# A change to a kernel

A Trainium2 kernel in raw Bass. Each change is traced through the code before it is run; then its result is given, and at the end why.

## The inputs

From the reference program:

~~~python
D_MODEL = 1024
BATCH = 1
SEQ = 512
DEPTH = 2
CHUNK = 64
SB_HEADS = 4
SB_HEAD_DIM = 64
SB_BLOCK = 128
GDN_HEADS = 4
GDN_HEAD_DIM = 128
GDN_CONV = 4
SC_WIDTH = 256
SC_CONV = 3
D_FF = 2816
PLE_DIM = 256
LN_EPS = 1e-5
NORM_EPS = 1e-6
ALPHA = (2 * DEPTH) ** 0.25
BETA = (8 * DEPTH) ** -0.25
SB_WIDTH = SB_HEADS * SB_HEAD_DIM
GDN_WIDTH = GDN_HEADS * GDN_HEAD_DIM
MIX_WIDTH = SB_WIDTH + GDN_WIDTH + SC_WIDTH
OFF_SB = 3 * SB_WIDTH
OFF_GDN_QKV = OFF_SB + 3 * GDN_WIDTH
OFF_GDN_Z = OFF_GDN_QKV + GDN_WIDTH
OFF_GDN_A = OFF_GDN_Z + GDN_HEADS
OFF_GDN_B = OFF_GDN_A + GDN_HEADS
IN_COLS = OFF_GDN_B + 3 * SC_WIDTH
HEAD_DIM = 128
N_MEM_TOK = 256
MEM_HEADS = 4
MEM_W = MEM_HEADS * HEAD_DIM
A_GROUPS = ((128, 1), (512, 4), (2048, 16))
N_A_GROUPS = len(A_GROUPS)
A_HEADS = 8
A_W = A_HEADS * HEAD_DIM
B_Q_HEADS = 8
B_KV_HEADS = 2
B_GROUP = B_Q_HEADS // B_KV_HEADS
B_W = B_Q_HEADS * HEAD_DIM
B_KV_W = B_KV_HEADS * HEAD_DIM
MIX_W = A_W
BRANCH_W = MIX_W + MEM_W
def setup_inputs(seed=0):
    out = dict(first_inputs(seed))
    for name, value in second_inputs(seed + 1).items():
        if name != "x":
            out[name + "_2"] = value
    return out
def setup_inputs(seed=0):
    import zlib
    import numpy as np
    out = dict(_drawn_inputs(seed))
    spreads = {}
    factors = {'gdn_norm_w': 8.0,
     'ple_b_gate': 8.0,
     'norm_g_2': 8.0,
     'mem_norm_g_2': 8.0,
     'mem_qn_g_2': 8.0,
     'mem_kn_g_2': 8.0,
     'qn_a_2': 8.0,
     'kn_a_2': 8.0,
     'qn_b_2': 8.0,
     'kn_b_2': 8.0}
    for name, (base, spread) in spreads.items():
        noise = np.random.default_rng([zlib.crc32(name.encode()), seed]).standard_normal(out[name].shape)
        drawn = base * np.exp(spread * noise) if base else spread * noise
        out[name] = __import__('jax').numpy.asarray(drawn.astype(out[name].dtype))
    for name, factor in factors.items():
        out[name] = (out[name] * factor).astype(out[name].dtype)
    return out
~~~

## The kernel

This version passes the check below. Parts that the changes do not touch are left out, as marked.

~~~python
from collections import namedtuple
from contextlib import ExitStack, contextmanager
import numpy as np
import concourse.bass as bass
from concourse import mybir
P = 128
S = 512
D = 1024
DC = D // P
DEPTH = 2
FF = 2816
FFC = FF // P
# ... lines 13 to 18 left out
RING = 4
UNIT = 1024
MIX_TILES = 28
N_MEM = 256
# ... lines 23 to 50 left out
M_ONES, M_IDENT, M_UPPER, M_SUFFIX, M_DIAG, M_LEVEL = range(6)
# ... lines 52 to 56 left out
class Link:
    def __init__(self, eng, sem):
        self.eng, self.sem, self.n = eng, sem, 0
    def __call__(self, ins):
        ins.then_inc(self.sem, 1)
        self.n = self.n + 1
        self.eng.wait_ge(self.sem, self.n)
# ... lines 64 to 86 left out
def build(nc, T):
    g = Chip()
    with ExitStack() as ctx:
# ... lines 90 to 100 left out
        g.Y, _ = place("Y", (P, DC, S), F32)
        g.XH, _ = place("x_hi", (P, DC, S), F32R)
        g.XL, _ = place("x_lo", (P, DC, S), F32R)
        g.T, _ = place("T", (P, 7, S), F32)
        g.vec, _ = place("vec", (P, N_VEC), F32)
# ... lines 106 to 112 left out
        def over(name, shape, dt, kib):
            t, off = place(name, shape, dt, arena + kib * 1024)
            assert off + int(np.prod(shape[1:])) * (2 if dt == BF16 else 4) <= end, name
            return t
# ... lines 117 to 137 left out
        g.VV = over("v_tok", (P, 3, 4, S), F32, 0)
        g.QR = over("qk", (P, 2, 6, S), F32, 24)
        g.O = over("o", (P, 12, S), F32, 48)
# ... lines 141 to 146 stand in the diff
        g.MEM = over("mem", (P, DC, N_MEM), F32, 48)
        g.MH = over("mem_hi", (P, DC, N_MEM), F32R, 56)
        g.ML = over("mem_lo", (P, DC, N_MEM), F32R, 64)
        g.MK = over("mem_k", (P, 4, N_MEM), F32, 48)
# ... lines 151 to 154 left out
        g.BK = over("b_k", (P, 2, S), F32, 4)
        g.BQ = over("b_q", (P, 8, S), F32, 8)
        g.ps = ctx.enter_context(nc.psum_tensor("ps", [P, 8, S], F32))
# ... lines 158 to 164 stand in the diff
            ab_t gates_in gates_out g_done gcol_mm gcol_done ug_done gb_mm eg_done kd_in kd_out egc_done
            dec_in dec_out kk_mm m_done kt_done kd_done vt_done vb_done c_done xmat_done xcopy_done ymat_done
            e_done qdec_done ks_done r_done vn_mm vn_done o_mm o_copied ds_mm s_done osq_done oss_mm osr_done
            memhi_done memlo_done qraw_done qsq_done qss_mm qrs_done qk_done vcopy_done
            s_mm smax_done p_done pn_done pt_mm ptc_done o_mm2 o_done gate_done silu_g_done gout_done ohi_done olo_done
            rms_done""".split()
        g.s = namedtuple("Semaphores", names)(*(ctx.enter_context(nc.semaphore(n)) for n in names))
        g.raw_landed = [ctx.enter_context(nc.semaphore(f"raw_landed{i}")) for i in range(RING)]
        block = ctx.enter_context(nc.Block())
        block.sync(lambda sp: sync_program(nc, sp, g, T))
# ... lines 175 to 186 left out
    u0, r0 = BASE["AB"][i], R_MEM[i]
# ... lines 188 to 201 left out
    for half in range(2):
# ... lines 203 to 262 left out
ATT_WIDTH = {"mem": N_MEM, "a": 768, "b": S}
# ... lines 264 to 271 left out
SB_START, SB_STEP = 7, 4
# ... lines 273 to 278 left out
def sb_head(v, lag):
    h, rest = divmod(v - SB_START - lag, SB_STEP)
    return h if rest == 0 and 0 <= h < HEADS else None
SB_OFF = (0, 512, 1024, 896)
# ... lines 283 to 302 stand in the diff
        src = w[u, :, :]
        if wait is not None:
            sp.wait_ge(s.lo_ready, wait)
# ... lines 306 to 311 stand in the diff
            sp.wait_ge(s.lo_ready, i * RING + (k - RING + 1))
            sp.dma_start(g.raw[:, k, :], src).then_inc(g.raw_landed[k], 16)
    for u in range(N_UNITS // RING * RING, N_UNITS):
        load(u % RING, u, u - RING + 1)
    for j in range(DC):
        sp.wait_ge(s.y_done, 72 + j + 1)
        sp.dma_start(T["out"][:, j, :], g.Y[:, j, :]).then_inc(s.out_landed, 16)
    sp.wait_ge(s.out_landed, 16 * DC)
def pool_program(nc, pool, g, T):
    s = g.s
    def low(k, ready):
        pool.wait_ge(s.hi_ready, ready)
        pool.tensor_tensor(g.wl[:, k, :], g.raw[:, k, :], g.wh[:, k, :], ALU.subtract).then_inc(s.lo_ready, 1)
    def low_many(u0, u1):
        u = u0
        while u < u1:
            loops = (u1 - u) // RING if u % RING == 0 else 0
            if loops > 1:
                with pool.Fori(u // RING, u // RING + loops) as i:
                    for k in range(RING):
                        low(k, i * RING + (k + 1))
# ... lines 333 to 347 left out
def act_program(nc, act, g, T):
    s, ps, flat = g.s, g.ps, g.flat
    link = Link(act, s.act_link)
    fn = nc.scalar.activation
    eps_ffn, eps_ln, eps_rms, one = (g.small[:, 15, k:k + 1] for k in range(4))
    def vec(name, k, n=1):
        return g.vec[:, VEC[name][0] + k:VEC[name][0] + k + n]
    def log_exp_tables():
        act.preload_act_table_set("natural_log_exp_and_others")
    def hi(u0, i=0):
        k = u0 % RING
        if u0 >= N_UNITS:
            return
        act.wait_ge(g.raw_landed[k], i * 16 + 16 * (u0 // RING + 1))
        if u0 >= RING:
            act.wait_ge(s.unit_done, i * RING + (u0 - RING + 1))
        fn(g.wh[:, k, :], g.raw[:, k, :], ACT.Copy).then_inc(s.hi_ready, 1)
    def hi_many(u0, n):
        loops = n // RING
        if loops > 1:
            with act.Fori(0, loops) as i:
                for k in range(RING):
                    hi(u0 + RING + k, i)
        else:
            loops = 0
        for k in range(loops * RING, n):
# ... lines 374 to 380 stand in the diff
        fn(out, out, ACT.Exp, scale=-0.5).then_inc(sem, 1)
# ... lines 382 to 391 stand in the diff
            act.wait_ge(s.norm_done, 8 * n + j + 1)
            fn(g.Y[:, j, :], g.Y[:, j, :], ACT.Identity, scale=vec("ln_g", 8 * n + j),
               bias=vec("ln_b", 8 * n + j)).then_inc(s.x_done, 1)
            act.wait_ge(s.x_done, 8 * n + j + 1)
            if n < 7:
                fn(g.XH[:, j, :], g.Y[:, j, :], ACT.Copy).then_inc(s.xhi_done, 1)
            else:
                square(X_TURN[0], j, g.Y[:, j, :])
                if j in (2, 4, 6):
                    hi(BASE["A"] + 4 + j // 2)
    def ffn(c, n):
        u0, v0 = BASE[f"in{c}"], BASE[f"out{c}"]
        act.preload_act_table(ACT.Silu)
        with act.Fori(0, FFC // 2) as i:
            for k in range(2):
                act.wait_ge(s.unit_done, i * 4 + (u0 + 2 * k + 1))
                fn(g.T[:, 4 + k, :], ps[:, k, :], ACT.Silu).then_inc(s.silu_done, 1)
                hi(u0 + 2 * k + 4, i)
                act.wait_ge(s.gated_done, i * 2 + (FFC * c + k + 1))
                hi(u0 + 2 * k + 5, i)
        hi_many(v0, FFC // 2)
        hi(v0 + FFC // 2 + 4)
# ... lines 414 to 426 stand in the diff
            if c == 3:
                act.dma_start(g.MEM[:, :, :], T["mem_t"]).then_inc(s.arena_landed, 16)
# ... lines 429 to 431 left out
    def mix_hi(m, k, chunk, src):
        fn(g.XH[:, chunk, :], src, ACT.Copy).then_inc(s.mixhi_done, 1)
    def mixer(m):
        u0 = BASE[f"mix{m}"]
        for v in range(29):
            for t in qk_tiles(v):
                if t >= 3:
                    act.wait_ge(s.qkn_done, 8 * m + t - 2)
                fn(g.T[:, 4 + t % 3, :], g.CV[:, t, :], ACT.Square).then_inc(s.qksq_done, 1)
            hi(u0 + v + 4)
            for t in qk_tiles(v):
                r = g.T[:, 4 + t % 3, :]
                act.wait_ge(s.ss_done, 8 * m + t + 1)
                inv_sqrt(r, ps[:, t % 3, :], 1.0, eps_rms, s.ssr_done)
# ... lines 446 to 460 left out
            if h is not None:
                sp = g.SP[:, h % 2, :]
# ... lines 463 to 467 left out
                fn(sp, sp, ACT.Ln, bias=one).then_inc(s.ln_done, 1)
# ... lines 469 to 472 left out
            if v == SB_START + 3:
# ... lines 474 to 478 left out
                fn(g.small[:, 8, 0:4], vec("a_log", 4 * m, 4), ACT.Exp).then_inc(s.gates_out, 1)
# ... lines 480 to 499 left out
        for e in range(m * (STEPS - NT), (m + 1) * (STEPS - NT)):
# ... lines 501 to 504 left out
            fn(g.XS[:, j % 2, :], ps[:, j % NT, :], ACT.Copy).then_inc(s.xcopy_done, 1)
        log_exp_tables()
        for n in range(NT + 2):
            if n < NT:
# ... lines 509 to 512 left out
                fn(g.VN[:, :], ps[:, 1, :], ACT.Copy).then_inc(s.vn_done, 1)
                act.wait_ge(s.o_mm, 4 * m + n + 1)
                fn(o, ps[:, 2, :].rearrange("p (h q) -> p h q", h=4), ACT.Copy).then_inc(s.o_copied, 1)
                act.wait_ge(s.o_copied, 4 * m + n + 1)
                fn(g.T[:, n, :].rearrange("p (h q) -> p h q", h=4), o, ACT.Square).then_inc(s.osq_done, 1)
            if 1 <= n <= NT:
                act.wait_ge(s.oss_mm, 4 * m + n)
                inv_sqrt(g.T[:, n - 1, :], ps[:, 4, :], 1.0 / P, eps_rms, s.osr_done)
            if n >= 2:
                cols = slice((n - 2) * P, (n - 1) * P)
                act.wait_ge(s.mixsrc_done, 6 * m + 2 + n - 1)
                fn(g.XH[:, 2:6, cols], g.CV[:, 0:4, cols], ACT.Copy).then_inc(s.mixhi_done, 1)
        n, v0 = mixer_norm(m), BASE[f"mixout{m}"]
# ... lines 526 to 546 stand in the diff
                act.wait_ge(s.y_done, 8 * n + j - 1)
            fn(g.T[:, 4 + j % 2, :], ps[:, 4 + j % 4, :], ACT.Sigmoid, bias=vec("ple_b", 8 * l + j))\
                .then_inc(s.sig_done, 1)
# ... lines 550 to 556 stand in the diff
        if r >= 2:
            act.wait_ge(s.qss_mm, r - 1)
        fn(g.T[:, r % 2, 0:width], src, ACT.Square).then_inc(s.qsq_done, 1)
    def qk_rstd(r, width=S):
# ... lines 561 to 563 left out
        inv_sqrt(g.RS[:, r % 2, 0:width], ps[:, 2, 0:width], 1.0 / P, eps_rms, s.qrs_done)
    flat_t = g.T[:, :, :].rearrange("p a b -> p (a b)")
    def group(op):
        e0, n, k = op
        if 1 <= k <= n:
# ... lines 569 to 573 left out
            fn(flat_t[:, 2560:2560 + width], flat[:, 6 * S:6 * S + width], ACT.Copy).then_inc(s.ptc_done, 1)
        if k < n:
# ... lines 576 to 582 left out
            src = buf if kind == "a" else ps[:, 4 + e % 2, 0:width]
            fn(buf, src, ACT.Exp, scale=SCALE, bias=g.small[:, 9, e % 2:e % 2 + 1],
# ... lines 585 to 599 stand in the diff
            for j in range(DC):
                act.wait_ge(s.y_done, 64 + j + 1)
                square(X_TURN[1], j, g.Y[:, j, :])
            for v in range(4):
                hi(u0 + v + 4)
# ... lines 605 to 611 stand in the diff
        for t in range(4, 6):
            hi(u0 + t + 4)
    def attend(i):
# ... lines 615 to 619 left out
        for op in PLANS[i]:
            if not isinstance(op, Unit):
                item(op)
            else:
                for mid in op.mid:
                    item(mid)
                hi(op.u + 4)
                if op.kind == "gate":
# ... lines 628 to 630 left out
                    fn(g.G[:, op.t, :], ps[:, op.t % 2, :], ACT.Copy).then_inc(s.gate_done, 1)
                elif op.r is not None:
                    qk_square(op.r, normed(g, op.r), N_MEM if op.kind == "mem_k" else S)
    def tail(i):
        u0 = BASE["AB"][i] + (U_A, U_B)[i] - 12
        act.preload_act_table(ACT.Silu)
        act.wait_ge(s.gate_done, 12 * i + 12)
        for t in range(13):
# ... lines 639 to 642 left out
            if t >= 1:
                act.wait_ge(s.gout_done, 12 * i + t)
                fn(g.OH[:, t - 1, :], g.O[:, t - 1, :], ACT.Copy).then_inc(s.ohi_done, 1)
            if t >= 6 and t % 2 == 0:
                hi(u0 + t // 2 - 3 + 4)
        if i == 0:
            act.wait_ge(s.olo_done, 12)
            act.dma_start(g.MEM[:, :, :], T["mem_t"]).then_inc(s.arena_landed, 16)
            act.dma_start(g.ROPE[:, :, :], T["rope_b"]).then_inc(s.arena_landed, 16)
        for v in range(4, 12):
            if i == 0 and v == 6:
                act.wait_ge(s.arena_landed, 16 * ARENA_LANDED[1])
                memory_squares(1)
            if i == 0 and v == 8:
# ... lines 657 to 667 stand in the diff
        ffn(2 * l, 4 * l)
        mixer(l)
# ... lines 670 to 675 left out
def dve_program(nc, dve, g, T):
    s, ps, flat = g.s, g.ps, g.flat
    link = Link(dve, s.dve_link)
    v = nc.vector
    ones, ident, upper = g.mat[:, M_ONES, :], g.mat[:, M_IDENT, :], g.mat[:, M_UPPER, :]
    def vec(name, k, n=1):
        return g.vec[:, VEC[name][0] + k:VEC[name][0] + k + n]
# ... lines 683 to 686 left out
    def over_cols(k, n):
        return g.small[:, k, 4 * n:4 * n + 4].unsqueeze(2).broadcast_to([P, 4, P])
# ... lines 689 to 708 stand in the diff
    def norm(n):
        mean, var = g.T[:, 4, :], g.T[:, 6, :]
        def after(j):
            if n < 7:
# ... lines 713 to 729 stand in the diff
    def ffn(c, n):
        u0, v0 = BASE[f"in{c}"], BASE[f"out{c}"]
        with dve.Fori(0, FFC // 2) as i:
            for k in range(2):
# ... lines 734 to 741 left out
                v.tensor_tensor(g.HL[:, j, :].rearrange("p a n -> p (a n)"), g.T[:, 6, :],
                                g.HH[:, j, :].rearrange("p a n -> p (a n)"), ALU.subtract).then_inc(s.hlo_done, 1)
# ... lines 744 to 756 stand in the diff
        v.tensor_tensor(g.XL[:, chunk, :], src, g.XH[:, chunk, :], ALU.subtract).then_inc(s.mixlo_done, 1)
    def mixer(m):
        u0 = BASE[f"mix{m}"]
        def convolve(t, src):
            def tap(d):
                return vec("conv", 48 * m + 12 * (3 - d) + t)
            link(v.tensor_scalar(g.CV[:, t, :], src, tap(0), None, ALU.mult))
            for d in (1, 2, 3):
                ins = v.scalar_tensor_tensor(out=g.CV[:, t, d:S], in0=src[:, 0:S - d], scalar=tap(d),
                                             in1=g.CV[:, t, d:S], op0=ALU.mult, op1=ALU.add)
# ... lines 767 to 769 left out
        def short_conv(t):
            c, h, b = (g.PR[:, 10 + 3 * t + k, :] for k in range(3))
            def tap(d):
                return vec("sconv", 6 * m + 2 * (2 - d) + t)
# ... lines 774 to 780 left out
        def decays(n):
# ... lines 782 to 784 left out
            v.tensor_tensor(g.small[:, 6, 4 * n:4 * n + 4], heads(ps[:, 0, :])[:, :, P - 1],
                            g.small[:, 5, 4 * n:4 * n + 4], ALU.subtract).then_inc(s.kd_in, 1)
# ... lines 787 to 796 left out
        for w in range(29):
            dve.wait_ge(s.unit_done, u0 + w + 1)
            src = ps[:, mix_bank(w), :]
            if w == 0:
                v.tensor_copy(g.AB[0:8, :], src[0:8, :]).then_inc(s.proj_evac, 1)
            elif V_CONV <= w < V_SC:
                convolve(w - V_CONV, src)
            else:
                k = w - V_SB + 4 if w < V_CONV else w - V_SC + 10 if w < V_Z else w - V_Z
                v.tensor_copy(g.PR[:, k, :], src).then_inc(s.proj_evac, 1)
# ... lines 807 to 824 left out
            if h is not None:
                sp = g.SP[:, h % 2, :]
# ... lines 827 to 835 left out
            if w == SB_START + 4:
                dve.wait_ge(s.gates_out, m + 1)
                ga, sp, gg, beta = (g.small[:, k, :] for k in (0, 2, 3, 4))
# ... lines 839 to 841 left out
                v.tensor_scalar(gg, sp, -1.0, None, ALU.mult).then_inc(s.g_done, 1)
# ... lines 843 to 884 left out
        for j in range(STEPS):
# ... lines 886 to 895 left out
            else:
                bank = 4 + 2 * (k % 2)
# ... lines 898 to 901 left out
                v.tensor_tensor(g.E[:, k, :], g.E[:, k, :], ps[:, bank, :], ALU.subtract).then_inc(s.e_done, 1)
# ... lines 903 to 916 left out
        for n in range(NT):
# ... lines 918 to 923 left out
            else:
                dve.wait_ge(s.ks_done, 3 * m + n)
                link(v.tensor_tensor(heads(g.TM[:, :]), heads(ps[:, 0, :]), over_cols(7, n), ALU.mult))
                v.tensor_tensor(heads(g.RT[:, :]), g.CV[:, 8:12, cols], heads(g.TM[:, :]), ALU.subtract)\
                    .then_inc(s.r_done, 1)
            gated(n)
            if n < NT - 1:
# ... lines 931 to 933 left out
                else:
# ... lines 935 to 937 left out
                    v.tensor_tensor(g.ST[:, :], g.ST[:, :], ps[:, 3, :], ALU.add).then_inc(s.s_done, 1)
                dve.wait_ge(s.s_done, 3 * m + n + 1)
        gated(NT)
# ... lines 941 to 989 stand in the diff
    def qk_apply(r, x, gain, width=S, rope=None):
        dve.wait_ge(s.qrs_done, r + 1)
        ins = v.scalar_tensor_tensor(out=x, in0=x, scalar=gain, in1=g.RS[:, r % 2, 0:width], op0=ALU.mult,
                                     op1=ALU.mult)
        if rope is not None:
# ... lines 995 to 1004 left out
            ins = v.tensor_tensor(x[0:n, :], x[0:n, :], swap, ALU.add)
# ... lines 1006 to 1012 left out
    def group(op):
        e0, n, k = op
        e = e0 + k
        if k < n:
# ... lines 1017 to 1021 left out
            if kind == "a":
                dve.wait_ge(s.pt_mm, e - 1)
                link(v.tensor_tensor(buf[:, 0:S], flat[:, 4 * S:5 * S], g.MASK[:, c * S:(c + 1) * S], ALU.add))
                link(v.tensor_tensor(buf[:, S:768], flat[:, 5 * S:5 * S + 256], g.MASK[:, 4 * S:4 * S + 256], ALU.add))
# ... lines 1026 to 1034 left out
            v.tensor_scalar(buf, buf, den, None, ALU.mult).then_inc(s.pn_done, 1)
    def memory(i):
        u0, (kb, vb) = BASE["AB"][i], MEM_BANK[i]
# ... lines 1038 to 1044 stand in the diff
        for t in range(2):
            v.tensor_copy(g.MV[:, t, :], ps[:, vb + t, :]).then_inc(s.vcopy_done, 1)
    def norm_tile(r, width):
        x = normed(g, r)
        if r % 56 < 8:
            i = r // 56
            qk_apply(r, x, vec("mem_k" if width == N_MEM else "mem_q", i), width)
        elif r < R_MEM[1]:
            t = (r - R_A) % 6
            qk_apply(r, x, vec("kn_a" if t % 2 else "qn_a", t // 2), rope=32)
        else:
            qk_apply(r, x, vec("kn_b" if r < R_B + 2 else "qn_b", 0), rope=P)
    def attend(i):
# ... lines 1058 to 1063 left out
        for op in PLANS[i]:
            if not isinstance(op, Unit):
                item(op)
            else:
# ... lines 1068 to 1079 left out
                elif op.r is not None:
                    qk_raw(op.r, op.u, normed(g, op.r), op.r % 2, N_MEM if op.kind == "mem_k" else S)
    def tail(i):
        u0 = BASE["AB"][i] + (U_A, U_B)[i] - 12
        for t in range(13):
# ... lines 1085 to 1089 left out
            if t >= 1:
                dve.wait_ge(s.ohi_done, 12 * i + t)
                v.tensor_tensor(g.OL[:, t - 1, :], g.O[:, t - 1, :], g.OH[:, t - 1, :], ALU.subtract)\
# ... lines 1093 to 1098 stand in the diff
                v.tensor_tensor(g.Y[:, j, :], g.Y[:, j, :], ps[:, j, :], ALU.add).then_inc(s.y_done, 1)
    v.memset(g.small[:, 15, 0:1], 4 * LN_EPS).then_inc(s.gated_done, 1)
    v.memset(g.small[:, 15, 1:2], LN_EPS).then_inc(s.consts_done, 1)
# ... lines 1102 to 1104 left out
    dve.wait_ge(s.x_landed, 16)
# ... lines 1106 to 1116 left out
def pe_program(nc, pe, g, T):
    s, ps, flat = g.s, g.ps, g.flat
    mm = nc.tensor.matmul
    ones, ident = g.mat[:, M_ONES, :], g.mat[:, M_IDENT, :]
    def weight(u):
        return g.wh[:, u % RING, :], g.wl[:, u % RING, :]
    def tile(u0, i, out, xh, xl, mid=()):
        wh, wl = weight(u0)
        pe.wait_ge(s.lo_ready, i * RING + (u0 + 1))
        for kc in range(DC):
            if kc == DC // 2:
                for op in mid:
                    item(op)
            c = slice(kc * P, (kc + 1) * P)
            mm(out, wh[:, c], xh[:, kc, :], start=kc == 0, stop=False)
            mm(out, wh[:, c], xl[:, kc, :], start=False, stop=False)
            ins = mm(out, wl[:, c], xh[:, kc, :], start=False, stop=kc == DC - 1)
        ins.then_inc(s.unit_done, 1)
    def first_tiles(q, u0, outs):
        pe.wait_ge(s.lo_ready, u0 + len(outs))
        for kc in range(DC):
            pe.wait_ge(s.xlo_done, 8 * q + kc + 1)
            c = slice(kc * P, (kc + 1) * P)
            for t, out in enumerate(outs):
                wh, wl = weight(u0 + t)
                mm(out, wh[:, c], g.XH[:, kc, :], start=kc == 0, stop=False)
                mm(out, wh[:, c], g.XL[:, kc, :], start=False, stop=False)
                ins = mm(out, wl[:, c], g.XH[:, kc, :], start=False, stop=kc == DC - 1)
                if kc == DC - 1:
                    ins.then_inc(s.unit_done, 1)
    def out_phase(v0, chunks, hi, lo, ready, halves=2):
        per = chunks // 2
        for half in range(halves):
            u0 = v0 + per * half
            def unit(k, i, first, last):
                u = u0 + k
                wh, wl = weight(u)
                pe.wait_ge(s.lo_ready, i * RING + (u + 1))
# ... lines 1155 to 1170 left out
            loops = (per - 2) // RING
            if loops > 1:
                with pe.Fori(0, loops) as i:
                    for k in range(RING):
# ... lines 1175 to 1177 left out
            for k in range(1 + RING * loops, per):
                unit(k, 0, False, k == per - 1)
    def out_tiles(u0):
        for q in range(4 * FFC):
# ... lines 1182 to 1187 left out
            mm(out, wh[:, c], g.HL[:, kc, :], start=False, stop=False)
            ins = mm(out, wl[:, c], g.HH[:, kc, :], start=False, stop=kc == FFC - 1)
# ... lines 1190 to 1205 stand in the diff
            for k in range(2):
                tile(u0 + 2 * k, i, ps[:, k, :], g.XH, g.XL)
                tile(u0 + 2 * k + 1, i, ps[:, 2 + k, :], g.XH, g.XL)
# ... lines 1209 to 1211 left out
        out_phase(v0, FFC, g.HH, g.HL, lambda k, half, i: pe.wait_ge(s.hlo_done, i * 8 + (FFC * c + 2 * k + 2)), 1)
        out_tiles(v0 + FFC // 2)
        stats(n)
    def mixer(m):
        u0 = BASE[f"mix{m}"]
        first_tiles(mixer_norm(m), u0, [ps[:, b, :] for b in range(4)])
        for v in range(4, 29):
            bank = mix_bank(v)
            last = [w for w in range(v) if mix_bank(w) == bank]
            if last:
                pe.wait_ge(s.proj_evac, 29 * m + last[-1] + 1)
            if bank in (4, 5) and v < V_CONV + 3:
                pe.wait_ge(s.sbv_copied, m + 1)
            tile(u0 + v, 0, ps[:, bank, :], g.XH, g.XL)
# ... lines 1226 to 1265 left out
            for t in qk_tiles(v):
# ... lines 1267 to 1271 left out
                mm(ps[:, t % 3, :], ones, g.T[:, 4 + t % 3, :], start=True, stop=True).then_inc(s.ss_done, 1)
# ... lines 1273 to 1277 left out
            if v >= V_DECAY:
# ... lines 1279 to 1286 left out
                mm(ps[:, 0, :], ones, g.T[:, n, :], start=True, stop=True).then_inc(s.gb_mm, 1)
# ... lines 1288 to 1347 left out
        def output_sum(n):
# ... lines 1349 to 1351 left out
            mm(ps[:, 4, :], ones, g.T[:, n, :], start=True, stop=True).then_inc(s.oss_mm, 1)
# ... lines 1353 to 1397 left out
        for j in range(3, DC):
            if j >= 4:
                pe.wait_ge(s.y_done, 8 * n + j - 3)
            tile(v0 + j, 0, ps[:, OUT_BANK[j % 4], :], g.XH, g.XL)
        stats(n)
    def ple(l):
        n, u0 = 4 * l + 3, BASE[f"ple{l}"]
        def projection(half):
            u = u0 + 3 + 2 * half
# ... lines 1407 to 1413 left out
                    ins = mm(ps[:, jj, :], wl[:, c], g.PH[:, kk, :], start=False, stop=kk == 1)
            ins.then_inc(s.unit_done, 1)
# ... lines 1416 to 1428 stand in the diff
    def value_unit(u, v, kks, width, hi, lo, cols, bank, mid=(), freed=None):
        wh, wl = weight(u)
        pe.wait_ge(s.lo_ready, u + 1)
        for kk in range(kks):
# ... lines 1433 to 1438 left out
            for t, c in enumerate(cols):
                if first and freed is not None:
                    pe.wait_ge(s.vcopy_done, freed + t + 1)
                out = ps[:, bank + t, 0:width]
                mm(out, hi[:, kc, c], wh[:, w], start=first, stop=False)
                mm(out, hi[:, kc, c], wl[:, w], start=False, stop=False)
                ins = mm(out, lo[:, kc, c], wh[:, w], start=False, stop=last)
# ... lines 1446 to 1510 left out
    def memory(i):
        u0, (kb, vb) = BASE["AB"][i], MEM_BANK[i]
        def key(t):
            tile(u0 + t, 0, ps[:, kb + t, 0:N_MEM], g.MH, g.ML)
        def value(t):
            value_unit(u0 + 2 + t, t, 2, S, g.MH, g.ML, natural[0:2], vb)
        pe.wait_ge(s.memlo_done, 8 * i + 8)
        if i == 0:
            pe.wait_ge(s.sig_done, 16)
            key(0)
            stats(7)
# ... lines 1522 to 1535 stand in the diff
        if isinstance(op, Group):
            group(op)
        else:
# ... lines 1539 to 1542 left out
            mm(ps[:, 2, 0:width], ones, g.T[:, r % 2, 0:width], start=True, stop=True).then_inc(s.qss_mm, 1)
    def attend(i):
        pe.wait_ge(s.xlo_done, 8 * (8 + i) + 8)
        pe.wait_ge(s.vcopy_done, V_MEM[i] + 2)
        for op in PLANS[i]:
            if not isinstance(op, Unit):
                item(op)
            elif op.kind == "a_v":
                grp, half = op.t % 12 // 4, op.t // 12
                if op.t % 12 == 0:
                    pe.wait_ge(s.qraw_done, R_A + 24 * half)
                    pe.wait_ge(s.qrs_done, R_A + 24 * half)
                value_unit(op.u, op.t % 4, 2, S, g.XH, g.XL, tokens if grp else natural, 0, op.mid,
                           V_A + 12 * half + 4 * (grp - 1) if grp else None)
            elif op.kind == "b_v":
# ... lines 1558 to 1560 left out
                value_unit(op.u, op.t, 4, 256, g.XH, g.XL, natural, 0, op.mid)
            elif op.kind == "gate":
# ... lines 1563 to 1565 left out
                tile(op.u, 0, ps[:, op.t % 2, :], g.XH, g.XL, op.mid)
            else:
# ... lines 1568 to 1571 left out
                if op.kind == "mem_k":
                    tile(op.u, 0, ps[:, op.r % 2, 0:N_MEM], g.MH, g.ML, op.mid)
                else:
                    tile(op.u, 0, ps[:, op.r % 2, :], g.XH, g.XL, op.mid)
    def tail(i):
        u0 = BASE["AB"][i] + (U_A, U_B)[i] - 12
        pe.wait_ge(s.o_done, N_TILES_ATT[i])
        pe.wait_ge(s.gate_done, 12 * i + 12)
# ... lines 1580 to 1586 stand in the diff
        ffn(2 * l, 4 * l)
        mixer(l)
# ... lines 1589 to 1603 left out
def weight_stream(x):
    parts = []
    for l in range(DEPTH):
        for half in range(2):
# ... lines 1608 to 1633 left out
    for half in range(2):
# ... lines 1635 to 1711 left out
    T = {k: nc.dram_tensor("in_" + k, a.shape, mybir.dt.from_np(a.dtype), kind="ExternalInput").ap()
         for k, a in arrays.items()}
# ... lines 1714 to 1717 left out
~~~

## The check

Each version is built for the chip and then run in the instruction-level simulator with its race detector on. The run must end, and the outputs must be finite and agree with the reference within bounds. A version can fail by a data race, a semaphore race, a deadlock, NaN or inf, wrong values, a read of memory that it has not written, or a refusal by the build. The simulator fills memory that was never written with NaN and refuses most reads of bytes that still belong to an earlier tile. The race detector takes semaphore waits and drains, with what follows from them, as order. Queue order serves between TensorE's matmuls and transposes, except in the row-tile case below; on another engine it does not order a compute instruction's write after an earlier compute instruction's read, whatever the distance. It also counts as data races, when nothing orders them, two engines on one PSUM bank and 32-partition quadrant, reads included; two matmuls from different row tiles of one tiling mode into one bank and quadrant; and two Pool instructions in which different Q7 cores both read or both write the same 16 partitions, the cores being counted from each operand's start partition. A wait on an engine's compute instruction covers its earlier compute instructions. Most reads of SBUF or PSUM bytes last written under another tensor's name are refused, padding included.

## Change 1, to the kernel above

~~~diff
--- before.py
+++ after.py
@@ -141,6 +141,7 @@
         g.MASK = over("masks", (P, 2304), BF16, 72)
         g.ROPE = over("rope", (P, 2, S), F32, 77)
         g.RS = over("rstd", (P, 2, S), F32, 81)
+        g.MT = over("mem_tmp", (P, 4, N_MEM), F32, 81)
         g.TR = over("rope_partner", (P, S), F32, 85)
         g.OH = over("o_hi", (P, 12, S), F32R, 0)
         g.OL = over("o_lo", (P, 12, S), F32R, 24)
@@ -158,7 +159,7 @@
         g.flat = g.ps[:, :, :].rearrange("p b n -> p (b n)")
         names = """x_landed const_landed arena_landed hi_ready lo_ready unit_done consts_done
             silu_done gated_done hhi_done hlo_done y_done ysum_done sq_done sqsum_done stat_done var_done
-            std_done norm_done x_done xhi_done xlo_done dve_link act_link out_landed
+            std_done norm_done x_done xhi_done xlo_done mean_sq mem_sq mem_sum mem_stat mem_std mem_rms dve_link act_link out_landed
             ph_done pl_done sig_done proj_evac cvs_done z_done
             sbvt_done sbv_copied z_mm zs_done ln_done sp_done suf_done arg_done att_done sbo_done
             mixsrc_done mixhi_done mixlo_done qksq_done ss_done ssr_done qkn_done
@@ -283,20 +284,16 @@
 SB_LEN = (512, 384, 256, 128)
 def mixer_norm(l):
     return 4 * l + 1
-MEM_TURN, X_TURN = (7, 10), (9, 11)
-MEM_STATS, X_STATS = (15, 19), (18, 20)
+X_TURN = (8, 9)
+SUMS = DC - 1
+X_STATS = (17, 18)
 MEM_BANK = ((6, 4), (0, 2))
 X_BANK = (3, 4)
-def turn(n):
-    return n if n < 7 else 8
-def stats_at(n):
-    return 2 * n + 2 if n < 7 else 17
 def gate_unit(u0, j):
     return u0 + j + (0, 0, 0, 1, 2, 2, 2, 2)[j]
 def sync_program(nc, sp, g, T):
     s = g.s
     w = T["weights"]
-    sp.dma_start(g.Y[:, :, :], T["x_t"]).then_inc(s.x_landed, 16)
     sp.dma_start(g.vec[:, :], T["vecs"]).then_inc(s.const_landed, 16)
     sp.dma_start(g.mat[:, :, :], T["mats"]).then_inc(s.const_landed, 16)
     def load(k, u, wait):
@@ -306,6 +303,8 @@
         sp.dma_start(g.raw[:, k, :], src).then_inc(g.raw_landed[k], 16)
     for u in range(RING):
         load(u, u, None)
+        if u == 0:
+            sp.dma_start(g.Y[:, :, :], T["x_t"]).then_inc(s.x_landed, 16)
     with sp.Fori(1, N_UNITS // RING) as i:
         for k in range(RING):
             src = w[bass.ds(sp.snap(i * RING + k), 1), :, :].rearrange("a p n -> p (a n)")
@@ -374,7 +373,7 @@
             hi(u0 + RING + k)
     def square(n, j, src, width=S):
         if j >= 2:
-            act.wait_ge(s.sqsum_done, 8 * n + j - 1)
+            act.wait_ge(s.sqsum_done, SUMS * n + j - 1)
         fn(g.T[:, 2 + j % 2, 0:width], src, ACT.Square).then_inc(s.sq_done, 1)
     def inv_sqrt(out, src, scale, eps, sem):
         link(fn(out, src, ACT.Ln, scale=scale, bias=eps))
@@ -382,10 +381,12 @@
     def norm(n, eps, squared=0):
         for j in range(squared, DC):
             act.wait_ge(s.y_done, 8 * n + j + 1)
-            square(turn(n), j, g.Y[:, j, :])
+            square(n, j, g.Y[:, j, :])
         log_exp_tables()
         if n == 7:
             hi(BASE["A"] + 4)
+        act.wait_ge(s.stat_done, 2 * n + 1)
+        fn(g.T[:, 0, :], ps[:, 0, :], ACT.Square, scale=1.0 / D).then_inc(s.mean_sq, 1)
         act.wait_ge(s.var_done, n + 1)
         inv_sqrt(g.T[:, 5, :], g.T[:, 6, :], 1.0, eps, s.std_done)
         for j in range(DC):
@@ -414,13 +415,13 @@
         hi(v0 + FFC // 2 + 5)
         for j in range(4):
             act.wait_ge(s.y_done, 8 * n + j + 1)
-            square(turn(n), j, g.Y[:, j, :])
+            square(n, j, g.Y[:, j, :])
         for k in range(2, FFC // 2):
             hi(v0 + FFC // 2 + k + 4)
             if k in (4, 7, 10):
                 j = 4 + (k - 4) // 3
                 act.wait_ge(s.y_done, 8 * n + j + 1)
-                square(turn(n), j, g.Y[:, j, :])
+                square(n, j, g.Y[:, j, :])
         if c % 2:
             act.wait_ge(s.unit_done, v0 + FFC)
             act.dma_start(g.PT_[:, :, :], T["p_t"][:, c // 2, :, :]).then_inc(s.arena_landed, 16)
@@ -526,21 +527,19 @@
         for j in range(DC):
             hi(v0 + j + 4)
             act.wait_ge(s.y_done, 8 * n + j + 1)
-            square(turn(n), j, g.Y[:, j, :])
+            square(n, j, g.Y[:, j, :])
         norm(n, eps_ln, squared=DC)
     def ple(l):
         n, u0 = 4 * l + 3, BASE[f"ple{l}"]
         act.wait_ge(s.arena_landed, (16, 80)[l])
         for k in range(2):
             fn(g.PH[:, k, :], g.PT_[:, k, :], ACT.Copy).then_inc(s.ph_done, 1)
-        if l == 1:
-            memory_squares(0)
         hi(u0 + 4)
-        if l == 1:
-            memory_split(0)
         act.preload_act_table(ACT.Sigmoid)
         for j in range(DC):
             if j == 4:
+                if l == 1:
+                    memory_squares(0)
                 hi(u0 + 9)
             act.wait_ge(s.unit_done, max(gate_unit(u0, j), u0 + 3) + 1)
             if j >= 2:
@@ -550,7 +549,11 @@
             hi(u0 + 5 + j + j // 4)
             if j >= 1:
                 act.wait_ge(s.y_done, 8 * n + j)
-                square(turn(n), j - 1, g.Y[:, j - 1, :])
+                square(n, j - 1, g.Y[:, j - 1, :])
+            if l == 1 and j == 4:
+                log_exp_tables()
+                memory_split(0)
+                act.preload_act_table(ACT.Sigmoid)
         norm(n, eps_ln, squared=DC - 1)
     def qk_square(r, src, width=S):
         act.wait_ge(s.qraw_done, r + 1)
@@ -585,15 +588,15 @@
                accum_out=g.small[:, 10, e % 2:e % 2 + 1]).then_inc(s.p_done, 1)
     def memory_squares(i):
         for j in range(DC):
-            square(MEM_TURN[i], j, g.MEM[:, j, :], N_MEM)
+            if j >= 2:
+                act.wait_ge(s.mem_sum, SUMS * i + j - 1)
+            fn(g.MT[:, 1 + j % 2, :], g.MEM[:, j, :], ACT.Square).then_inc(s.mem_sq, 1)
     def memory_split(i):
-        act.wait_ge(s.stat_done, MEM_STATS[i])
-        bank = (7, 0)[i]
-        inv_sqrt(g.T[:, 5, 0:N_MEM], ps[:, bank, 0:N_MEM], 1.0 / D, eps_rms, s.std_done)
+        act.wait_ge(s.mem_stat, i + 1)
+        inv_sqrt(g.MT[:, 3, :], ps[:, (7, 0)[i], 0:N_MEM], 1.0 / D, eps_rms, s.mem_std)
         for j in range(DC):
-            act.wait_ge(s.rms_done, 16 * i + j + 1)
-            fn(g.MH[:, j, :], g.T[:, 2 + j % 2, 0:N_MEM], ACT.Copy).then_inc(s.memhi_done, 1)
-        act.wait_ge(s.memlo_done, 8 * i + 8)
+            act.wait_ge(s.mem_rms, 8 * i + j + 1)
+            fn(g.MH[:, j, :], g.MT[:, 1 + j % 2, :], ACT.Copy).then_inc(s.memhi_done, 1)
     def memory(i):
         u0 = BASE["AB"][i]
         if i == 1:
@@ -605,7 +608,7 @@
         act.wait_ge(s.stat_done, X_STATS[i])
         inv_sqrt(g.T[:, 5, :], ps[:, X_BANK[i], :], 1.0 / D, eps_rms, s.std_done)
         for j in range(DC):
-            act.wait_ge(s.rms_done, 16 * i + 8 + j + 1)
+            act.wait_ge(s.rms_done, 8 * i + j + 1)
             fn(g.XH[:, j, :], g.T[:, 2 + j % 2, :], ACT.Copy).then_inc(s.xhi_done, 1)
         for t in range(2):
             qk_square(R_MEM[i] + t, g.MK[:, t, :], N_MEM)
@@ -657,11 +660,12 @@
                 log_exp_tables()
                 memory_split(1)
             hi(u0 + v + 4)
-    for k in range(RING):
-        hi(k)
+    hi(0)
     act.wait_ge(s.x_landed, 16)
     for j in range(DC):
         fn(g.XH[:, j, :], g.Y[:, j, :], ACT.Copy).then_inc(s.xhi_done, 1)
+    for k in range(1, RING):
+        hi(k)
     act.wait_ge(s.const_landed, 32)
     act.wait_ge(s.consts_done, 3)
     for l in range(DEPTH):
@@ -689,20 +693,24 @@
     def small4(k):
         return g.small[:, k, :].rearrange("p (n h) -> p n h", h=4)
     def sum_y(q, j):
+        if j == SUMS:
+            return
         dve.wait_ge(s.y_done, 8 * q + j + 1)
         if j == 0:
             v.tensor_copy(g.T[:, 0, :], g.Y[:, j, :]).then_inc(s.ysum_done, 1)
         else:
             v.tensor_tensor(g.T[:, 0, :], g.T[:, 0, :], g.Y[:, j, :], ALU.add).then_inc(s.ysum_done, 1)
-        dve.wait_ge(s.ysum_done, 8 * q + j + 1)
-    def sum_sq(n, j, width=S):
-        acc, sq = g.T[:, 1, 0:width], g.T[:, 2 + j % 2, 0:width]
-        dve.wait_ge(s.sq_done, 8 * n + j + 1)
+        dve.wait_ge(s.ysum_done, SUMS * q + j + 1)
+    def add_up(acc, sq, j, sem, count):
         if j == 0:
-            v.tensor_copy(acc, sq).then_inc(s.sqsum_done, 1)
+            v.tensor_copy(acc, sq).then_inc(sem, 1)
         else:
-            v.tensor_tensor(acc, acc, sq, ALU.add).then_inc(s.sqsum_done, 1)
-        dve.wait_ge(s.sqsum_done, 8 * n + j + 1)
+            v.tensor_tensor(acc, acc, sq, ALU.add).then_inc(sem, 1)
+        dve.wait_ge(sem, count)
+    def sum_sq(n, j):
+        if j < SUMS:
+            dve.wait_ge(s.sq_done, 8 * n + j + 1)
+            add_up(g.T[:, 1, :], g.T[:, 2 + j % 2, :], j, s.sqsum_done, SUMS * n + j + 1)
     def low(q, j):
         dve.wait_ge(s.xhi_done, 8 * q + j + 1)
         v.tensor_tensor(g.XL[:, j, :], g.Y[:, j, :], g.XH[:, j, :], ALU.subtract).then_inc(s.xlo_done, 1)
@@ -713,17 +721,21 @@
                 low(n + 1, j)
             else:
                 sum_sq(X_TURN[0], j)
-        dve.wait_ge(s.stat_done, stats_at(n))
-        link(v.tensor_scalar(mean, ps[:, 0, :], 1.0 / D, None, ALU.mult))
-        link(v.tensor_tensor(g.T[:, 0, :], mean, mean, ALU.mult))
+        dve.wait_ge(s.stat_done, 2 * n + 2)
+        dve.wait_ge(s.mean_sq, n + 1)
         link(v.scalar_tensor_tensor(out=var, in0=ps[:, 1, :], scalar=1.0 / D, in1=g.T[:, 0, :],
                                     op0=ALU.mult, op1=ALU.subtract))
         v.tensor_scalar(var, var, 0.0, None, ALU.max).then_inc(s.var_done, 1)
-        dve.wait_ge(s.std_done, turn(n) + 1)
-        link(v.tensor_tensor(mean, mean, g.T[:, 5, :], ALU.mult))
+        link(v.tensor_scalar(mean, ps[:, 0, :], 1.0 / D, None, ALU.mult))
+        def centre(j):
+            if j < DC:
+                link(v.tensor_tensor(g.Y[:, j, :], g.Y[:, j, :], mean, ALU.subtract))
+        centre(0)
+        centre(1)
+        dve.wait_ge(s.std_done, n + 1)
         for j in range(DC):
-            link(v.tensor_tensor(g.Y[:, j, :], g.Y[:, j, :], g.T[:, 5, :], ALU.mult))
-            v.tensor_tensor(g.Y[:, j, :], g.Y[:, j, :], mean, ALU.subtract).then_inc(s.norm_done, 1)
+            v.tensor_tensor(g.Y[:, j, :], g.Y[:, j, :], g.T[:, 5, :], ALU.mult).then_inc(s.norm_done, 1)
+            centre(j + 2)
             if j >= 1:
                 after(j - 1)
         after(DC - 1)
@@ -744,13 +756,12 @@
                 dve.wait_ge(s.hlo_done, i * 2 + (FFC * c + k + 1))
         for half in range(2):
             for j in range(4 * half, 4 * half + 4):
+                if j:
+                    sum_sq(n, j - 1)
                 dve.wait_ge(s.unit_done, v0 + FFC // 2 + (-(-FFC * (j - 3) // DC) if half else 0))
                 v.scalar_tensor_tensor(out=g.Y[:, j, :], in0=g.Y[:, j, :], scalar=2 * ALPHA, in1=ps[:, j, :],
                                        op0=ALU.mult, op1=ALU.add).then_inc(s.y_done, 1)
                 sum_y(n, j)
-                if j % 4:
-                    sum_sq(turn(n), j - 1)
-            sum_sq(turn(n), 4 * half + 3)
         norm(n)
     def mix_low(m, k, chunk, src):
         dve.wait_ge(s.mixhi_done, 8 * m + k + 1)
@@ -941,49 +952,51 @@
         gated(NT + 1)
         n, v0 = mixer_norm(m), BASE[f"mixout{m}"]
         for j in range(DC):
+            if j:
+                sum_sq(n, j - 1)
             dve.wait_ge(s.unit_done, v0 + j + 1)
             v.scalar_tensor_tensor(out=g.Y[:, j, :], in0=g.Y[:, j, :], scalar=ALPHA, in1=ps[:, OUT_BANK[j % 4], :],
                                    op0=ALU.mult, op1=ALU.add).then_inc(s.y_done, 1)
             sum_y(n, j)
-            if j:
-                sum_sq(turn(n), j - 1)
-        sum_sq(turn(n), DC - 1)
         norm(n)
     def ple(l):
         n = 4 * l + 3
         for k in range(2):
             dve.wait_ge(s.ph_done, 2 * l + k + 1)
             v.tensor_tensor(g.PL[:, k, :], g.PT_[:, k, :], g.PH[:, k, :], ALU.subtract).then_inc(s.pl_done, 1)
-        if l == 1:
-            memory_norm(0)
         for j in range(DC):
+            if j:
+                sum_sq(n, j - 1)
             dve.wait_ge(s.sig_done, 8 * l + j + 1)
             link(v.tensor_tensor(g.T[:, 6, :], g.T[:, 4 + j % 2, :], ps[:, j % 4, :], ALU.mult))
             v.scalar_tensor_tensor(out=g.Y[:, j, :], in0=g.Y[:, j, :], scalar=ALPHA, in1=g.T[:, 6, :],
                                    op0=ALU.mult, op1=ALU.add).then_inc(s.y_done, 1)
             sum_y(n, j)
-            if j:
-                sum_sq(turn(n), j - 1)
-        sum_sq(turn(n), DC - 1)
+            if l == 1 and j == 3:
+                memory_sums(0)
+            if l == 1 and j == 4:
+                memory_norm(0)
         norm(n)
-    def rms(o, k0, src, gain, hi, lo, sem_hi, sem_lo, width):
-        dve.wait_ge(s.std_done, o + 1)
+    def rms(src, gain, hi, lo, temp, rstd, sem, sem_hi, sem_lo, k0):
+        def rest(j):
+            dve.wait_ge(sem_hi, k0 + j + 1)
+            v.tensor_tensor(lo[:, j, :], temp[j % 2], hi[:, j, :], ALU.subtract).then_inc(sem_lo, 1)
         for j in range(DC):
-            t = g.T[:, 2 + j % 2, 0:width]
             if j >= 2:
                 dve.wait_ge(sem_lo, k0 + j - 1)
-            v.scalar_tensor_tensor(out=t, in0=src[:, j, :], scalar=vec(gain[0], gain[1] + j), in1=g.T[:, 5, 0:width],
-                                   op0=ALU.mult, op1=ALU.mult).then_inc(s.rms_done, 1)
+            v.scalar_tensor_tensor(out=temp[j % 2], in0=src[:, j, :], scalar=vec(gain[0], gain[1] + j), in1=rstd,
+                                   op0=ALU.mult, op1=ALU.mult).then_inc(sem, 1)
             if j >= 1:
-                rest(hi, lo, sem_hi, sem_lo, k0, j - 1, width)
-        rest(hi, lo, sem_hi, sem_lo, k0, DC - 1, width)
+                rest(j - 1)
+        rest(DC - 1)
+    def memory_sums(i):
+        for j in range(SUMS):
+            dve.wait_ge(s.mem_sq, 8 * i + j + 1)
+            add_up(g.MT[:, 0, :], g.MT[:, 1 + j % 2, :], j, s.mem_sum, SUMS * i + j + 1)
     def memory_norm(i):
-        for j in range(DC):
-            sum_sq(MEM_TURN[i], j, N_MEM)
-        rms(MEM_TURN[i], 8 * i, g.MEM[:, :, :], ("mem_g", 8 * i), g.MH, g.ML, s.memhi_done, s.memlo_done, N_MEM)
-    def rest(hi, lo, sem_hi, sem_lo, k0, j, width):
-        dve.wait_ge(sem_hi, k0 + j + 1)
-        v.tensor_tensor(lo[:, j, :], g.T[:, 2 + j % 2, 0:width], hi[:, j, :], ALU.subtract).then_inc(sem_lo, 1)
+        dve.wait_ge(s.mem_std, i + 1)
+        rms(g.MEM, ("mem_g", 8 * i), g.MH, g.ML, [g.MT[:, 1, :], g.MT[:, 2, :]], g.MT[:, 3, :], s.mem_rms,
+            s.memhi_done, s.memlo_done, 8 * i)
     def qk_raw(r, u, out, bank, width=S):
         dve.wait_ge(s.unit_done, u + 1)
         v.tensor_copy(out, ps[:, bank, 0:width]).then_inc(s.qraw_done, 1)
@@ -1038,7 +1051,9 @@
         if i == 1:
             for j in range(DC):
                 sum_sq(X_TURN[1], j)
-        rms(X_TURN[i], 8 * (8 + i), g.Y[:, :, :], ("norm_g", 8 * i), g.XH, g.XL, s.xhi_done, s.xlo_done, S)
+        dve.wait_ge(s.std_done, X_TURN[i] + 1)
+        rms(g.Y, ("norm_g", 8 * i), g.XH, g.XL, [g.T[:, 2, :], g.T[:, 3, :]], g.T[:, 5, :], s.rms_done,
+            s.xhi_done, s.xlo_done, 8 * (8 + i))
         for t in range(2):
             qk_raw(R_MEM[i] + t, u0 + t, g.MK[:, t, :], kb + t, N_MEM)
         dve.wait_ge(s.unit_done, u0 + 6)
@@ -1093,6 +1108,7 @@
                     .then_inc(s.olo_done, 1)
         for half in range(2):
             if i == 0 and half:
+                memory_sums(1)
                 memory_norm(1)
             dve.wait_ge(s.unit_done, u0 + 6 * half + 6)
             for j in range(4 * half, 4 * half + 4):
@@ -1190,16 +1206,33 @@
             if q % DC == DC - 1:
                 ins.then_inc(s.unit_done, 1)
     def stats(n):
-        pe.wait_ge(s.ysum_done, 8 * n + 8)
-        pe.wait_ge(s.sqsum_done, 8 * turn(n) + 8)
-        mm(ps[:, 0, :], ones, g.T[:, 0, :], start=True, stop=True).then_inc(s.stat_done, 1)
-        mm(ps[:, 1, :], ones, g.T[:, 1, :], start=True, stop=True).then_inc(s.stat_done, 1)
-    def rms_stats(o, bank, width):
-        pe.wait_ge(s.sqsum_done, 8 * o + 8)
-        mm(ps[:, bank, 0:width], ones, g.T[:, 1, 0:width], start=True, stop=True).then_inc(s.stat_done, 1)
+        pe.wait_ge(s.ysum_done, SUMS * (n + 1))
+        mm(ps[:, 0, :], ones, g.T[:, 0, :], start=True, stop=False)
+        pe.wait_ge(s.sqsum_done, SUMS * (n + 1))
+        mm(ps[:, 1, :], ones, g.T[:, 1, :], start=True, stop=False)
+        pe.wait_ge(s.y_done, 8 * n + 8)
+        mm(ps[:, 0, :], ones, g.Y[:, SUMS, :], start=False, stop=True).then_inc(s.stat_done, 1)
+        pe.wait_ge(s.sq_done, 8 * n + 8)
+        mm(ps[:, 1, :], ones, g.T[:, 2 + SUMS % 2, :], start=False, stop=True).then_inc(s.stat_done, 1)
+    def rms_stats(i):
+        o, bank = X_TURN[i], X_BANK[i]
+        pe.wait_ge(s.sqsum_done, SUMS * (o + 1))
+        mm(ps[:, bank, :], ones, g.T[:, 1, :], start=True, stop=False)
+        pe.wait_ge(s.sq_done, 8 * o + 8)
+        mm(ps[:, bank, :], ones, g.T[:, 2 + SUMS % 2, :], start=False, stop=True).then_inc(s.stat_done, 1)
+    def memory_stats(i, bank):
+        pe.wait_ge(s.mem_sum, SUMS * (i + 1))
+        pe.wait_ge(s.mem_sq, 8 * i + 8)
+        mm(ps[:, bank, 0:N_MEM], ones, g.MT[:, 0, :], start=True, stop=False)
+        mm(ps[:, bank, 0:N_MEM], ones, g.MT[:, 1 + SUMS % 2, :], start=False, stop=True).then_inc(s.mem_stat, 1)
     def ffn(c, n):
         u0, v0 = BASE[f"in{c}"], BASE[f"out{c}"]
-        first_tiles(n, u0, [ps[:, b, :] for b in (0, 2, 1, 3)])
+        if c:
+            first_tiles(n, u0, [ps[:, b, :] for b in (0, 2, 1, 3)])
+        else:
+            pe.wait_ge(s.xlo_done, 8)
+            for k, b in enumerate((0, 2, 1, 3)):
+                tile(u0 + k, 0, ps[:, b, :], g.XH, g.XL)
         pe.wait_ge(s.silu_done, FFC * c + 2)
         pe.wait_ge(s.gated_done, FFC * c + 2)
         with pe.Fori(1, FFC // 2) as i:
@@ -1416,13 +1449,15 @@
         first_tiles(n, u0, [ps[:, 4 + jj, :] for jj in range(3)])
         pe.wait_ge(s.pl_done, 2 * l + 2)
         projection(0)
-        if l == 1:
-            rms_stats(MEM_TURN[0], 7, N_MEM)
-            pe.wait_ge(s.std_done, MEM_TURN[0] + 1)
         tile(gate_unit(u0, 3), 0, ps[:, 7, :], g.XH, g.XL)
         pe.wait_ge(s.y_done, 8 * n + 4)
         projection(1)
         for j in range(4, 8):
+            if l == 1 and j == 5:
+                pe.wait_ge(s.sig_done, 12)
+                memory_stats(0, 7)
+            if l == 1 and j == 7:
+                pe.wait_ge(s.mem_std, 1)
             tile(gate_unit(u0, j), 0, ps[:, j, :], g.XH, g.XL)
         if l == 0:
             stats(n)
@@ -1522,14 +1557,14 @@
             key(1)
             for t in range(4):
                 value(t)
-            rms_stats(X_TURN[0], X_BANK[0], S)
+            rms_stats(0)
         else:
             pe.wait_ge(s.y_done, 68)
             for t in range(2):
                 key(t)
             for t in range(2):
                 value(t)
-            rms_stats(X_TURN[1], X_BANK[1], S)
+            rms_stats(1)
             for t in range(2, 4):
                 value(t)
     def item(op):
@@ -1580,7 +1615,7 @@
         def ready(k, half, _):
             pe.wait_ge(s.olo_done, 12 * i + 2 * k + 2)
             if i == 0 and half and k == 4:
-                rms_stats(MEM_TURN[1], 0, N_MEM)
+                memory_stats(1, 0)
         out_phase(u0, 12, g.OH, g.OL, ready)
     pe.wait_ge(s.const_landed, 32)
     for l in range(DEPTH):
~~~

### Trace

1. The diff in order.
   - MT (P,4,256) F32 is placed at 81 KiB, over RS. Six semaphores are added.
   - X_TURN becomes (8,9), X_STATS (17,18), SUMS 7.
   - Sync issues the Y load after raw unit 0.
   - ACT `square` paces on 7 sums per turn. `norm` adds a Square of ps bank 0 into T[0].
   - ACT `ple` moves memory squares and split to j=4. Both use MT and mem_* semaphores.
   - The memlo_done wait goes, and rms_done is renumbered.
   - ACT start does hi(0), the XH copies, then hi(1..3).
   - DVE `sum_y` and `sum_sq` skip j=7, `norm` centres and then scales, and `sum_sq(j-1)` moves ahead of y j.
   - DVE `rms`, `memory_sums` and `memory_norm` are rewritten.
   - PE `stats`, `rms_stats` and `memory_stats` are pairs of accumulating matmuls. ffn(0) starts with plain `tile` calls. `ple` moves the memory statistics to j=5.

2. Counters. Turns 0..7 give sq_done 64, sqsum_done 56, ysum_done 56 and stat_done 16. Turn 8 then has its first sum at 57, its seventh at 63, its eighth square at 72 and stat 17. Turn 9 ends at 70, 80 and 18. std_done is 8 after norm 7, then 9 and 10, matching `X_TURN[i] + 1`. X rms_done runs 1..8 and 9..16, matching `8 * i + j + 1`. Memory uses mem_sum 7/14, mem_sq 8/16, mem_stat 1/2, mem_std 1/2 and mem_rms 8/16. All agree.

3. `stats`, middle turn n=3. Bank 0 gets T[0] with start=True at ysum_done 28. Bank 1 gets T[1] at sqsum_done 28. Bank 0 then adds Y[:,7] at y_done 32, and bank 1 adds T[3] at sq_done 32. Each bank's first write starts its own group, and the second accumulates where bits were set. All operands are F32 tensors in SBUF. The sums cover 7+1 chunks, so the totals are complete.

4. Does the earlier start of bank 0 or 1 meet a reader of y 7? ysum 7 implies y 0..6 are done. In ffn, y 7 reads bank 7. In `ple`, y 7 reads bank 3 (`ps[:, j % 4, :]`) and ACT reads bank 7. In the mixer it reads OUT_BANK[3], whose definition is left out. Banks 0, 1, 2 and 4 carry the last chunk's `ks`, `vn`, `o` and `oss`. The deciding line is unseen, so nothing is charged to it.

5. ACT `norm`. It waits `s.stat_done, 2 * n + 1`, incremented by bank 0's second matmul. That increment covers the PE read of T[0], so writing T[0] is ordered. PE may still be writing bank 1, a different bank. DVE waits for 2n+2 and `mean_sq` before reading bank 1, T[0] and later bank 0, so ACT and DVE are never together in bank 0. DVE reads bank 0 for mean after var_done; could PE overwrite it? The next `first_tiles` waits xlo_done, a later DVE instruction. After stats(7), PE goes to bank 7, banks 4 and 5, and bank 3. Closed.

6. Centre and scale. centre(0) and centre(1) are linked before std_done, and centre(j+2) follows scale j. At j=5 centre(7) runs and j=6 and 7 call nothing. Each Y[j] is centred under a link before scaling, giving (y-mean)*rstd. ACT overwrites Y[j] only after norm_done 8n+j+1. The PE read of Y[7] ended before stat 2n+2.

7. T[2]/T[3] reuse. Square j=7 writes T[3] after sqsum 7n+6, the read of j=5. Next turn's j=1 writes T[3], which PE read last. ACT has passed var_done, and DVE had waited 2n+2. For T[2], square 6 was consumed by sqsum 7n+7, which PE and then var_done carry. The first sum of the next turn writes T[1] after stat 2n+2. Closed.

8. `sum_sq(j-1)` ahead of y j: a cycle? In ffn at j=7 DVE waits for square 6, issued by ACT at k=10 after hi(v0+25), which needs unit_done v0+22. The printed part of `out_tiles` takes no y wait, and half 1 reads banks 4..7; lines 1182 to 1187 are left out. In the mixer, square j-1 needs y j-1, unit j-1 and, from square 2 on, the sum of square j-3, which DVE takes before y j-1. PE tile j waits y_done 8n+j-3, already met. In `ple`, iteration 3 gives sigmoid 3, hi(u0+8) with unit_done u0+5 (gate 3), then square 2; DVE takes sum 2 and forms y 3. No cycle.

9. `ple(1)` around j=4. ACT memory squares pace on mem_sum, served by DVE's `memory_sums(0)` right after y 3. hi(u0+9) needs unit_done u0+6, which is projection(1) after y_done 8n+4, already posted. Sigmoid 4 uses gate unit u0+6. ACT does hi(u0+10), square 3, then waits mem_stat 1. PE runs gate 4 in bank 4, then waits `s.sig_done, 12`: eight from layer 0 plus sigmoids 0..3, so gate 3's read of bank 7 is over. `memory_stats` writes bank 7. DVE takes sum_sq 3, y 4, then mem_std 1. ACT and DVE then alternate mem_rms/memhi. PE runs gates 5 and 6 and takes mem_std 1 before gate 7 rewrites bank 7. No engine waits on a later instruction of another.

10. MT hazards. Square 7 goes to MT[2] after mem_sum 6. PE reads MT[0] and MT[2]. `rms` rewrites MT[1]/MT[2] only after mem_std, which follows mem_stat. The j>=2 rewrites wait memlo_done, whose subtraction had waited for ACT's copy. Was the removed memlo wait protecting anything else? It kept ACT off T[2]/T[3], and those bytes are no longer memory temporaries. Later RS writes come after ACT waits on the X rms_done, posted by DVE after the memory work, and a wait on an engine's compute instruction covers its earlier compute instructions.

11. MT in `tail(0)`. RS readers on DVE precede gout_done, which ACT waits before memory_squares(1). MT is written under its own name before each read, and RS likewise by `inv_sqrt`. MT ends at 85 KiB, where TR begins. In `ple(1)`, MEM, MH, ML, MASK and ROPE fill 48..81. The placement of PT_, PH and PL is left out. `memory_stats(1, 0)` writes bank 0 after mem_sum 14, past DVE's first-half reads. ACT's read of bank 0 precedes memlo_done 16, which PE awaits before key writes there.

12. Start. raw 0, then Y, then raw 1..3 need nothing from consumers. hi(0) needs raw_landed[0] at 16. The XH copies need x_landed, and DVE makes XL. PE waits xlo_done 8 and then lo_ready 1..4 in turn, with banks 0, 2, 1, 3 as before. Unit_done still rises by one per unit. The order holds.

13. Memory turn 0 and norm 7. ACT's hi(A+4) needs key(0), issued before stats(7), whose inputs are ready. key(0) sits in bank 6 after sig_done 16. `rms_stats(0)` gets sqsum 63 and sq_done 72 from `after` and ACT's loop. For turn 9, bank 4 is written after sqsum 70, beyond the tail's y reads.

14. Weighing. Counters, slots and waits close on the printed lines. The riskiest new access is ACT's Square of bank 0 into T[0], closed by `act.wait_ge(s.stat_done, 2 * n + 1)` with DVE's `s.mean_sq, n + 1`. The residue is OUT_BANK[3] and other unseen placements. The forecast is a pass.

Verdict before the run: it passes the check (chance of passing: 80 in 100).

### Result

The version passed the check.

## Why change 1 passed

A near version deadlocked:

~~~text
DeadlockException: Deadlock detected!
simulate(): machine quiescent with 13 timeline(s) still parked — deadlock:
  Core 0: ACT waits for DVE, DVE waits for ACT.
  The program has branches, so an instruction said to be still to come may never run.
  Core 0: ACT is stuck at I-2135 (Activation, kernel.py:593): mem_sum (Sem124) is 0 and must be >= 1. DVE I-6320 (TensorCopy, kernel.py:706) would add 1, but comes 2 instructions after I-6317, where DVE is stuck; 13 more instructions would add to it.
  Core 0: DVE is stuck at I-6317 (TensorTensor, kernel.py:708): sq_done (Sem113) is 59 and must be >= 60. ACT I-2157 (Activation, kernel.py:377) would add 1, but comes 13 instruct
~~~

From that version to this one:

~~~diff
--- before.py
+++ after.py
@@ -757,9 +757,10 @@
         for half in range(2):
             for j in range(4 * half, 4 * half + 4):
+                if j:
+                    sum_sq(n, j - 1)
                 dve.wait_ge(s.unit_done, v0 + FFC // 2 + (-(-FFC * (j - 3) // DC) if half else 0))
                 v.scalar_tensor_tensor(out=g.Y[:, j, :], in0=g.Y[:, j, :], scalar=2 * ALPHA, in1=ps[:, j, :],
                                        op0=ALU.mult, op1=ALU.add).then_inc(s.y_done, 1)
                 sum_y(n, j)
-                sum_sq(n, j)
         norm(n)
     def mix_low(m, k, chunk, src):
@@ -952,9 +953,10 @@
         n, v0 = mixer_norm(m), BASE[f"mixout{m}"]
         for j in range(DC):
+            if j:
+                sum_sq(n, j - 1)
             dve.wait_ge(s.unit_done, v0 + j + 1)
             v.scalar_tensor_tensor(out=g.Y[:, j, :], in0=g.Y[:, j, :], scalar=ALPHA, in1=ps[:, OUT_BANK[j % 4], :],
                                    op0=ALU.mult, op1=ALU.add).then_inc(s.y_done, 1)
             sum_y(n, j)
-            sum_sq(n, j)
         norm(n)
     def ple(l):
@@ -964,4 +966,6 @@
             v.tensor_tensor(g.PL[:, k, :], g.PT_[:, k, :], g.PH[:, k, :], ALU.subtract).then_inc(s.pl_done, 1)
         for j in range(DC):
+            if j:
+                sum_sq(n, j - 1)
             dve.wait_ge(s.sig_done, 8 * l + j + 1)
             link(v.tensor_tensor(g.T[:, 6, :], g.T[:, 4 + j % 2, :], ps[:, j % 4, :], ALU.mult))
@@ -969,5 +973,4 @@
                                    op0=ALU.mult, op1=ALU.add).then_inc(s.y_done, 1)
             sum_y(n, j)
-            sum_sq(n, j)
             if l == 1 and j == 3:
                 memory_sums(0)
~~~

The easiest place to break is `ple(1)`. There ACT runs `memory_squares(0)` at the top of j=4, before `square(n, j - 1, g.Y[:, j - 1, :])` issues square 3.

From its third chunk on, `memory_squares` waits `s.mem_sum`, first for 7*0+2-1 = 1. In `ple(1)` DVE raises `mem_sum` only in `memory_sums(0)`, which it calls at the end of j=3. So nothing before that call on DVE may need square 3.

The passing version keeps this right with `if j: sum_sq(n, j - 1)` at the top of the loop. At j=3 DVE needs square 2 (`sq_done` 8*7+3 = 59), then forms y 3 and runs `memory_sums(0)`. Square 3 is asked for only at the top of j=4.

The near version called `sum_sq(n, j)` straight after `sum_y(n, j)`. At j=3 it waited for `sq_done` 8*7+3+1 = 60. The message shows exactly this: `sq_done` is 59 and must be >= 60 on DVE, while ACT is stuck with `mem_sum` 0, needing 1. Each engine's missing increment stands behind its own wait.

The deciding rule comes from the code and the message: an engine's later instruction cannot satisfy a wait that the engine's own blocked instruction needs met first.

The trace in hindsight. The forecast was right. Steps 8 and 9 decided it. Step 8 has DVE take "sum 2" and form y 3. Step 9 has the memory squares served "right after y 3", then square 3 and `sum_sq` 3. Recounted, 59, 60 and `mem_sum` 1 fit that order.

None of them is false. Step 14 named the bank 0 Square as the riskiest access; the near run shows a tighter place in `ple(1)`, which steps 8 and 9 had closed.

Steps 4, 8 and 11 rested partly on left-out lines: OUT_BANK, part of `out_tiles`, and the placement of `PT_`, `PH` and `PL`. The pass settles these doubts for the simulator only; a chip run is not run.

To carry over. When a second chain of squares and sums is put inside a loop that already has one, write out each engine's order at the insertion iteration and check that neither engine waits for an item the other issues only after its own wait.
